# A change to a kernel

A Trainium2 kernel in Tile for eight cores. Each change is traced through the code before it is run; then its result is given, and at the end why.

## The inputs

From the reference program:

~~~python
D_MODEL = 1024
BATCH = 1
SEQ = 1024
DEPTH = 1
DEC_BATCH = 1
DEC_SEQ = 1024
PAST_LEN = 128
D_MIX = D_MODEL
MLA_HEADS = 4
NOPE_DIM = 128
ROPE_DIM = 64
V_DIM = 128
QK_DIM = NOPE_DIM + ROPE_DIM
Q_LORA = 256
KV_LORA = 128
ROPE_THETA = 10000.0
Q_BLOCK = 128
MLA_WIDTH = MLA_HEADS * V_DIM
FOURIER_WIDTH = D_MIX - MLA_WIDTH
F_GROUPS = 8
F_GROUP_DIM = FOURIER_WIDTH // F_GROUPS
D_IN = Q_LORA + KV_LORA + ROPE_DIM + FOURIER_WIDTH
D_FF = int(math.ceil(8 * D_MODEL / 3 / 256) * 256)
N_MOD = 6
EPS = 1e-6
kernel_name = "hybrid_mla_fnet_adaln_encoder"
_drawn_inputs = setup_float32
def setup_float32(seed: int = 0) -> dict:
    key = jax.random.key(0)
    ks = jax.random.split(key, 24)
    f32 = jnp.float32
    def nrm(k, shape, fan_in, mult=1.0):
        return jax.random.normal(k, shape, f32) * (mult * fan_in ** -0.5)
    def gain(k, shape):
        return 1.0 + 0.05 * jax.random.normal(k, shape, f32)
    return {
        "x_prompt": jax.random.normal(ks[0], (BATCH, SEQ, D_MODEL), f32),
        "x_sample": jax.random.normal(ks[1], (DEC_BATCH, DEC_SEQ, D_MODEL), f32),
        "c_prompt": jax.random.normal(ks[2], (BATCH, D_MODEL), f32),
        "c_sample": jax.random.normal(ks[3], (DEC_BATCH, D_MODEL), f32),
        "w_ada": nrm(ks[4], (DEPTH, D_MODEL, N_MOD * D_MODEL), D_MODEL, 0.5),
        "b_ada": 0.02 * jax.random.normal(ks[5], (DEPTH, N_MOD * D_MODEL), f32),
        "g_mix": gain(ks[6], (DEPTH, D_MODEL)),
        "w_in": nrm(ks[7], (DEPTH, D_MODEL, D_IN), D_MODEL),
        "g_q_lat": gain(ks[8], (DEPTH, Q_LORA)),
        "w_uq": nrm(ks[9], (DEPTH, Q_LORA, MLA_HEADS * QK_DIM), Q_LORA),
        "g_kv_lat": gain(ks[10], (DEPTH, KV_LORA)),
        "w_ukv": nrm(ks[11], (DEPTH, KV_LORA, MLA_HEADS * (NOPE_DIM + V_DIM)), KV_LORA),
        "w_four": nrm(ks[12], (DEPTH, F_GROUPS, F_GROUP_DIM, F_GROUP_DIM), F_GROUP_DIM),
        "w_out": nrm(ks[13], (DEPTH, D_MIX, D_MODEL), D_MIX),
        "g_ffn": gain(ks[14], (DEPTH, D_MODEL)),
        "w_gate": nrm(ks[15], (DEPTH, D_MODEL, D_FF), D_MODEL),
        "w_up": nrm(ks[16], (DEPTH, D_MODEL, D_FF), D_MODEL),
        "w_down": nrm(ks[17], (DEPTH, D_FF, D_MODEL), D_FF),
        "g_final": gain(ks[18], (D_MODEL,)),
    }
def setup_float32(seed=0):
    import zlib
    import numpy as np
    out = dict(_drawn_inputs(seed))
    spreads = {}
    factors = {'b_ada': 2.799,
     'g_mix': 6.41,
     'g_q_lat': 8.0,
     'w_uq': 3.144,
     'g_kv_lat': 8.0,
     'g_ffn': 3.898}
    for name, (base, spread) in spreads.items():
        noise = np.random.default_rng([zlib.crc32(name.encode()), seed]).standard_normal(out[name].shape)
        drawn = base * np.exp(spread * noise) if base else spread * noise
        out[name] = __import__('jax').numpy.asarray(drawn.astype(out[name].dtype))
    for name, factor in factors.items():
        out[name] = (out[name] * factor).astype(out[name].dtype)
    return out
def setup_inputs():
    return {k: jnp.asarray(v).astype(jnp.bfloat16) for k, v in setup_float32(0).items()}
~~~

## The kernel

This version passes the check below. Parts that the changes do not touch are left out, as marked.

~~~python
import math
import ml_dtypes
import numpy as np
import concourse.bass as bass
import concourse.tile as tile
from concourse import mybir
from concourse.libnrt import PhysicalAddress, get_dma_mask_from_physical, logical_to_physical_core_id
BF = mybir.dt.bfloat16
F32 = mybir.dt.float32
H = mybir.dt.float16
I32 = mybir.dt.int32
AF = mybir.ActivationFunctionType
ALU = mybir.AluOpType
AX = mybir.AxisListType
EPS = 1e-6
GROUP = [list(range(8))]
ALL8 = ("core_a", "core_b", "hbm")
NF = 22
SC = 1.0 / math.sqrt(192.0)
def input_shard_spec():
    return {
        "x_prompt": (None, ALL8, None),
        "x_sample": (None, ALL8, None),
        "c_prompt": (None, ALL8),
        "c_sample": (None, ALL8),
        "w_ada": (None, ALL8, None),
        "w_four": (None, ("core_b", "hbm"), None, None),
    }
def _consts():
# ... lines 30 to 35 left out
    to = two_pi * np.outer(n, ko)
    tab = np.concatenate([np.cos(te), np.sin(te)[:, :256], np.cos(to), np.sin(to)], axis=1)
    tab = np.concatenate([tab, np.zeros((512, 1))], axis=1)
    tab = tab.reshape(4, 128, 1026).transpose(1, 0, 2)
# ... lines 40 to 60 left out
        tab=np.ascontiguousarray(tab).astype(np.float16),
# ... lines 62 to 64 left out
def kernel(tc, ins, outs):
    nc = tc.nc
    K = {k: nc.inline_tensor(v, name="cst_" + k) for k, v in _consts().items()}
    V, A, G, T = nc.vector, nc.scalar, nc.gpsimd, nc.tensor
    KB = 1024
    with tc.sbuf_pool(name="sb", bufs=1) as sb, \
            tc.sbuf_pool(name="wk", bufs=2) as wk, \
            tc.sbuf_pool(name="mm", bufs=1) as mm, \
            tc.tile_pool(name="dr", bufs=1, space=bass.MemoryType.DRAM) as dr, \
            tc.psum_pool(name="psa", bufs=2) as psa, \
            tc.psum_pool(name="psb", bufs=4) as psb:
        def big():
            return psa.tile([128, 1024], F32, name="big", tag="big")
        def small(shape=(128, 512), dt=F32):
            return psb.tile(list(shape), dt, name="small", tag="small")
        size_of = {BF: 2, H: 2, F32: 4}
        cur = [0]
        def at(off, name, shape, dt):
            n = size_of[dt]
            for d in shape[1:]:
                n *= d
            cur[0] = off + (n + 31) // 32 * 32
            return mm.tile(list(shape), dt, name=name, offset=off)
        def nxt(name, shape, dt):
            return at(cur[0], name, shape, dt)
        wada = at(32 * KB, "wada", [128, 6144], BF)
        hT = at(44 * KB, "hT", [128, 8, 2, 128], H)
        win = at(16 * KB, "win", [128, 8, 960], BF)
# ... lines 93 to 104 left out
        tab = at(64 * KB, "tab", [128, 4, 1026], H)
# ... lines 106 to 108 left out
        fs = nxt("fs", [128, 8, 128], H)
        fa = nxt("fa", [128, 8, 128], H)
        uv = nxt("uv", [128, 2, 4, 128], H)
        pq = nxt("pq", [128, 2, 514], H)
        ys = nxt("ys", [128, 8, 128], H)
# ... lines 114 to 116 left out
        abm = nxt("abm", [128, 3, 128], H)
        cs = nxt("cs", [128, 3, 128], H)
        assert cur[0] <= 92 * KB, cur[0]
        vta = at(92 * KB, "vta", [128, 8, 256], H)
        wk_s = at(100 * KB, "wk_s", [128, 4, 256], H)
        qab = nxt("qab", [128, 4, 2, 128], H)
        qpe = nxt("qpe", [128, 2, 2, 128], H)
        ya = nxt("ya", [128, 8, 128], H)
        qsw = nxt("qsw", [128, 2, 2, 128], H)
        assert cur[0] <= 108 * KB, cur[0]
        wout = at(108 * KB, "wout", [128, 8, 1024], BF)
# ... lines 128 to 131 left out
        PE_, SP_ = mybir.EngineType.PE, mybir.EngineType.SP
        order_cm = tc.manual_schedule(engines={PE_, SP_, mybir.EngineType.DVE, mybir.EngineType.Activation})
        order_cm.__enter__()
        def after(ins, dep):
            tc.add_manual_dep(ins.ins, dep.ins.name, mybir.DependencyInfo(mybir.DependencyClass.Sync, mybir.DependencyReason.DATA), reason="paced load")
            return ins
        pool_last = [None]
        def pool_chain(ins):
            if pool_last[0] is not None:
                tc.add_manual_dep(ins.ins, pool_last[0].ins.name, mybir.DependencyInfo(mybir.DependencyClass.NoSync, mybir.DependencyReason.DATA), reason="pool order")
            pool_last[0] = ins
            return ins
        def marker():
            t = wk.tile([1, 8], F32, name="mark", tag="mark", bufs=8)
            return pool_chain(G.memset(t[:], 0.0))
        def exchange(dst, src, pat, stream):
            with tc.collective(replica_groups=GROUP, shared_outs=[dst], sems=1, stream=stream) as cx:
                inc = cx.remote_dma_broadcast_einops(dst, src, remote_sem=cx.sems[0], **{pat[0]: pat[1]})
                cx.wait_inc(cx.sems[0], inc, acquire=[dst])
            pool_chain(cx.last_trigger)
            return marker()
        def rroot2(ss, n):
            ms = wk.tile([128, 1], F32, name="ms", tag="ms1", bufs=4)
            r = wk.tile([128, 1], F32, name="r", tag="r1", bufs=4)
            add = ss[:, 0:1]
            for j in range(1, ss.shape[1] - 1):
                t = wk.tile([128, 1], F32, name="msp", tag="msp", bufs=4)
                pool_chain(G.tensor_tensor(t[:], add, ss[:, j:j + 1], ALU.add))
                add = t[:]
            pool_chain(G.tensor_scalar(ms[:], ss[:, ss.shape[1] - 1:], add, n * EPS, ALU.add, ALU.add))
            pool_chain(G.tensor_tensor(r[:], ms[:], nhalf[:, 0:1], ALU.pow))
            return r
        def rroot(ss, n, width):
            r = wk.tile([128, width], F32, name="r", tag=f"r{width}", bufs=4)
            ms = wk.tile([128, width], F32, name="ms", tag=f"ms{width}", bufs=4)
            pool_chain(G.tensor_scalar(ms[:], ss, n * EPS, None, ALU.add))
            pool_chain(G.tensor_tensor(r[:], ms[:], nhalf[:, 0:width], ALU.pow))
            return r
        c2 = sb.tile([128, 2], BF, name="c2")
        nc.sync.dma_start(c2[:, 0:1], ins["c_prompt"][:].rearrange("o p -> p o"))
        nc.scalar.dma_start(c2[:, 1:2], ins["c_sample"][:].rearrange("o p -> p o"))
        ids = sb.tile([128, 256], H, name="ids")
        idb, idt = ids[:, 0:128].bitcast(BF), ids[:, 128:256]
        nhalf = sb.tile([128, 2], F32, name="nhalf")
        V.memset(nhalf[:], -0.5)
        V.memset(stg[:], 0.0)
        V.memset(pq[:, 1, 512:514], 0.0)
        V.memset(w4[:], 0.0)
        for lo in range(0, 2048, 1024):
            nc.sync.dma_start(wada[:, lo:lo + 1024], ins["w_ada"][0][:, lo:lo + 1024])
        nc.sync.dma_start(xs[:, 0, :], ins["x_prompt"][0])
        nc.sync.dma_start(ids[:], K["ident"][:])
# ... lines 184 to 188 left out
        for row, nm, nr in ((0, "g_mix", 8), (19, "b_ada", 48), (18, "g_kv_lat", 1), (8, "g_ffn", 8), (16, "g_q_lat", 2)):
# ... lines 190 to 193 left out
        warm = sb.tile([1, 8], F32, name="warm")
        V.memset(warm[:], 0.0)
        A.activation(warm[:], warm[:], AF.Tanh)
        wsrc = ins["w_in"][0].rearrange("(k p) f -> p k f", p=128)
        def load_win(lo, hi, step):
            return [nc.sync.dma_start(win[:, k:k + step, lo:hi], wsrc[:, k:k + step, lo:hi]) for k in range(0, 8, step)]
        th = sb.tile([128, 2], F32, name="th")
        A.activation(th[:], c2[:], AF.Tanh, scale=0.5)
        scv = sb.tile([128, 2], H, name="scv")
        V.scalar_tensor_tensor(scv[:], th[:], 1.0, c2[:], ALU.add, ALU.mult)
        def matvec_psum(cts):
            p = small((128, 2 * len(cts)))
            for i, ct in enumerate(cts):
                T.matmul(p[:, 2 * i:2 * i + 2], lhsT=wada[:, ct * 128:(ct + 1) * 128], rhs=scv[:], start=True, stop=True)
            return p
        def matvec_copy(p, nm):
            m = sb.tile([128, p.shape[1]], F32, name=nm)
            V.tensor_scalar(m[:], p[:], 0.5, None, ALU.mult)
            return m
        def gather_cols(m):
            allm = sb.tile([128, 8, m.shape[1]], F32, name="all" + m.name)
            trig = exchange(allm[:], m[:], ("repeat", "R p f -> S p R f"), m.name)
            return allm, trig
        def total(allm):
            s = sb.tile([128, allm.shape[2] // 2, 2], F32, name="sum" + allm.name)
            V.tensor_reduce(s[:].rearrange("p a b -> p (a b)"), allm[:].rearrange("p r f -> p f r"), AX.X, ALU.add)
            return s
        def dummy(n):
            p = small()
            for _ in range(n):
                T.matmul(p[:], lhsT=idt, rhs=wada[:, 0:512], start=True, stop=True)
        ssx = sb.tile([128, 2], F32, name="ssx")
        rx = []
        def x_scale(s):
            jnk = wk.tile([128, 1024], BF, name="jnk", tag="jnk", bufs=1)
            A.activation(jnk[:], xs[:, s, :], AF.Square, accum_out=ssx[:, s:s + 1])
            rx.append(rroot(ssx[:, s:s + 1], 1024.0, 1))
# ... lines 231 to 235 left out
        for lo in (3072, 4096, 2048, 5120):
# ... lines 237 to 251 left out
        def finish_mod(s, bcols, gcol, nm):
            sh = sb.tile([128, 16, 2], F32, name="mb" + nm)
            V.tensor_tensor(sh[:], s[:], bcols.unsqueeze(2).to_broadcast([128, 16, 2]), ALU.add)
            a = sb.tile([128, 8, 2], F32, name="a" + nm)
            V.scalar_tensor_tensor(a[:], sh[:, 8:16, :], 1.0, gcol.unsqueeze(2).to_broadcast([128, 8, 2]), ALU.add, ALU.mult)
            return a, sh
        def x_scaled(s):
            xn = wk.tile([128, 1024], H, name="xn", tag="xn")
            V.tensor_scalar(xn[:], xs[:, s, :], rx[s][:], 32.0, ALU.mult, ALU.mult)
            return xn
        def x_turn(xn):
            p = small((128, 8, 128), H)
            for k in range(8):
                T.transpose(p[:, k, :], xn[:, k * 128:(k + 1) * 128], idt)
            return p
# ... lines 267 to 269 left out
        colv = sb.tile([128, 128], F32, name="colv")
# ... lines 271 to 289 left out
        gqs = sb.tile([128, 2], F32, name="gqs")
        V.tensor_scalar(gqs[:], gq, 16.0 * SC, None, ALU.mult)
        zkv = small((128, 2, 192))
        for s in range(2):
            for k in range(8):
                T.matmul(zkv[:, s, :], lhsT=hT[:, k, s, :], rhs=win[:, k, 256:448], start=(k == 0), stop=(k == 7))
        ssk = sb.tile([128, 2], F32, name="ssk")
        for s in range(2):
            jnk = wk.tile([128, 1024], BF, name="jnk", tag="jnk", bufs=1)
            A.activation(jnk[:, 0:128], zkv[:, s, 0:128], AF.Square, accum_out=ssk[:, s:s + 1])
        rkv = rroot(ssk[:], 128.0, 2)
        def zf(s):
            p = small()
            for k in range(8):
                T.matmul(p[:], lhsT=hT[:, k, s, :], rhs=win[:, k, 448:960], start=(k == 0), stop=(k == 7))
            dst = fs[:, 4 * s:4 * s + 4, :].rearrange("p a b -> p (a b)")
            if s == 0:
                A.activation(dst, p[:], AF.Copy)
            else:
                V.tensor_copy(dst, p[:])
        zq = small((128, 2, 256))
        for s in range(2):
            for k in range(8):
                T.matmul(zq[:, s, :], lhsT=hT[:, k, s, :], rhs=win[:, k, 0:256], start=(k == 0), stop=(k == 7))
        V.tensor_tensor(kt1[:], zkv[:, :, 128:192], rk[:, 0:64].unsqueeze(1).to_broadcast([128, 2, 64]), ALU.mult)
        V.tensor_tensor(kt2[:, :, 0:32], zkv[:, :, 160:192], rk[:, 64:96].unsqueeze(1).to_broadcast([128, 2, 32]), ALU.mult)
        V.tensor_tensor(kt2[:, :, 32:64], zkv[:, :, 128:160], rk[:, 96:128].unsqueeze(1).to_broadcast([128, 2, 32]), ALU.mult)
        for d in range(2):
            V.tensor_tensor(kvn[:, 1, :, d * 64:d * 64 + 64], kt1[:], kt2[:], ALU.add)
        for s in range(2):
            V.tensor_scalar(kvn[:, 0, s, :], zkv[:, s, 0:128], rkv[:, s:s + 1], math.sqrt(128.0), ALU.mult, ALU.mult)
# ... lines 321 to 330 left out
        ssq = sb.tile([128, 2], F32, name="ssq")
        for s in range(2):
            jnk = wk.tile([128, 1024], BF, name="jnk", tag="jnk", bufs=1)
            A.activation(jnk[:, 0:256], zq[:, s, :], AF.Square, accum_out=ssq[:, s:s + 1])
        rq_ = rroot(ssq[:], 256.0, 2)
        kvT_p = small((128, 4, 128), H)
        for s in range(2):
            for j in range(2):
                T.transpose(kvT_p[:, 2 * s + j, :], kvn[:, j, s, :], idt)
        V.tensor_copy(kvs[:], kvT_p[:].rearrange("p a b -> p (a b)"))
        trigk = exchange(kva[:], kvs[:], ("repeat", "R p f -> S p R f"), "kva")
        kv4 = kva[:].rearrange("p r (a b) -> p r a b", a=4)
        zf(0)
        for hp in range(2):
            p2 = small((128, 2, 2, 128))
            for i in range(2):
                for k in range(2):
                    T.matmul(p2[:, k, i, :], lhsT=tr[hp][:, 2 * i + k, :], rhs=tr[hp][:, 4 + i, :], start=True, stop=True)
            A.activation(amat[:, :, 2 * hp:2 * hp + 2, :], p2[:], AF.Copy)
        for s in range(2):
            V.tensor_scalar(qn[:, s, :], zq[:, s, :], rq_[:, s:s + 1], None, ALU.mult)
        exchange(vta[:], kvn[:, 0].rearrange("p s f -> p (s f)"), ("repeat", "R p f -> S p R f"), "vta")
        qT_p = small((128, 2, 2, 128), H)
        for s in range(2):
            for k in range(2):
# ... lines 356 to 360 left out
        all2, _ = gather_cols(m2)
# ... lines 362 to 389 left out
        x2 = sb.tile([128, 2, 1024], F32, name="x2")
        h2T = sb.tile([128, 8, 2, 128], H, name="h2T")
        aT = sb.tile([128, NF, 2, 128], BF, name="aT")
        gab = sb.tile([128, 2, 2, 1024], H, name="gab")
        sps = {}
        prs, pts, rls, ons = {}, {}, {}, [None, None]
        def scores(u):
            s, h = divmod(u, 4)
            sp = big()
            bp = 64 * (h % 2)
            for half in range(2):
                T.matmul(sp[:, half * 512:(half + 1) * 512], lhsT=qab[:, h, s, :], rhs=kv4[:, 4 * half:4 * half + 4, 2 * s, :], start=True, stop=False)
            for half in range(2):
                lo = bp if u < 2 else 64 * half
                q = qpe if lo == bp else qsw
                T.matmul(sp[:, half * 512:(half + 1) * 512], lhsT=q[lo:lo + 64, h // 2, s, :], rhs=kv4[lo:lo + 64, 4 * half:4 * half + 4, 2 * s + 1, :], start=False, stop=True)
            sps[u] = sp
        def soft(u):
            sp = sps[u]
            nb = wk.tile([128, 1], F32, name="nb", tag="nb", bufs=4)
            V.tensor_reduce(nb[:], sp[:], AX.X, ALU.max, negate=True)
            pr = wk.tile([128, 1024], H, name="pr", tag="pr", bufs=2)
            ls = wk.tile([128, 1], F32, name="ls", tag="ls", bufs=8)
            A.activation(pr[:], sp[:], AF.Exp, bias=nb[:], accum_out=ls[:])
            prs[u] = pr
            rls[u] = ls
        def transposes(u):
            tp = small((128, 8, 128), H)
            for r in range(8):
                T.transpose(tp[:, r, :], prs[u][:, r * 128:(r + 1) * 128], idt)
            pt = wk.tile([128, 8, 128], H, name="pt", tag="pt", bufs=2)
            if u % 2 == 0:
                V.tensor_copy(pt[:], tp[:])
            else:
                A.activation(pt[:], tp[:], AF.Copy)
            pts[u] = pt
        def pv(u):
            s, h = divmod(u, 4)
            if h == 0:
                ons[s] = wk.tile([128, 4, 128], H, name="on", tag="on", bufs=2)
            o = small((128, 128))
            for r in range(8):
                T.matmul(o[:], lhsT=pts[u][:, r, :], rhs=vta[:, r, s * 128:(s + 1) * 128], start=(r == 0), stop=(r == 7))
            rl = wk.tile([128, 1], F32, name="rl", tag="rl", bufs=4)
            V.reciprocal(rl[:], rls[u][:])
            V.tensor_scalar(ons[s][:, h, :], o[:], rl[:], None, ALU.mult)
        yTs, oTs = [None, None], [None, None]
        def turn(s):
            p = small((128, 4, 128), H)
            for h in range(4):
                T.transpose(p[:, h, :], ons[s][:, h, :], idt)
            oTs[s] = wk.tile([128, 4, 128], H, name="oT", tag="oT", bufs=2)
            V.tensor_copy(oTs[s][:], p[:])
        def values(s):
            p = small((128, 4, 128))
            for h in range(4):
                T.matmul(p[:, h, :], lhsT=wk_s[:, h, 128:256], rhs=oTs[s][:, h, :], start=True, stop=True)
            yT = wk.tile([128, 4, 128], H, name="yT", tag="yT", bufs=2)
            A.activation(yT[:], p[:], AF.Copy)
            yTs[s] = yT
        ss2 = [sb.tile([128, 2], F32, name=f"ss2{s}") for s in range(2)]
        def project(s, half):
            o = small()
            c = slice(half * 512, (half + 1) * 512)
            for k in range(8):
                lh = ya[:, 4 * s + k, :] if k < 4 else yTs[s][:, k - 4, :]
                kk = k + 4 if k < 4 else k - 4
                T.matmul(o[:], lhsT=lh, rhs=wout[:, kk, c], start=(k == 0), stop=(k == 7))
            V.tensor_tensor(x2[:, s, c], o[:], gab[:, 0, s, c], ALU.mult)
            V.tensor_tensor(x2[:, s, c], x2[:, s, c], xs[:, s, c], ALU.add)
            jnk = wk.tile([128, 1024], BF, name="jnk", tag="jnk", bufs=1)
            A.activation(jnk[:, 0:512], x2[:, s, c], AF.Square, accum_out=ss2[s][:, half:half + 1])
        xns = [None, None]
        def norm2_x(s):
            r2 = rroot2(ss2[s][:], 1024.0)
            xns[s] = wk.tile([128, 1024], H, name="xn", tag="xn")
            V.tensor_scalar(xns[s][:], x2[:, s, :], r2[:], 32.0, ALU.mult, ALU.mult)
        def norm2(s):
            xn = xns[s]
            for half in range(2):
                p = small((128, 4, 128), H)
                for j in range(4):
                    k = 4 * half + j
                    T.transpose(p[:, j, :], xn[:, k * 128:(k + 1) * 128], idt)
                for j in range(4):
                    k = 4 * half + j
                    if half == 0:
                        A.activation(h2T[:, k, s, :], p[:, j, :], AF.Identity, scale=a2[:, k, s:s + 1], bias=b2[:, k, s:s + 1])
                    else:
                        V.tensor_scalar(h2T[:, k, s, :], p[:, j, :], a2[:, k, s:s + 1], b2[:, k, s:s + 1], ALU.mult, ALU.add)
        def fourier_a():
            for (src, lo, n, dst) in (
                (0, 0, 257, pq[:, 0, 0:514:2]),
                (0, 257, 256, pq[:, 1, 0:512:2]),
                (1, 513, 256, pq[:, 0, 1:512:2]),
                (1, 769, 256, pq[:, 1, 1:512:2]),
            ):
                p = small()
                for j in range(4):
                    T.matmul(p[:, 0:n], lhsT=uv[:, src, j, :], rhs=tab[:, j, lo:lo + n], start=(j == 0), stop=(j == 3))
                if src == 0:
                    A.activation(dst, p[:, 0:n], AF.Copy)
                else:
                    V.tensor_copy(dst, p[:, 0:n])
        def fourier_b():
            for half in range(2):
                p = small()
                if half == 0:
                    rp, rs_ = pq[:, 0, 0:512], pq[:, 1, 0:512]
                else:
                    rp, rs_ = pq[:, 0, 512:0:-1], pq[:, 1, 512:0:-1]
                T.matmul(p[:], lhsT=abm[:, 0, :], rhs=rp, start=True, stop=False)
                T.matmul(p[:], lhsT=abm[:, 2 if half == 0 else 1, :], rhs=rs_, start=False, stop=True)
                A.activation(ys[:, 4 * half:4 * half + 4, :].rearrange("p a b -> p (a b)"), p[:], AF.Copy)
            trigy = exchange(ya[:], ys[:], ("rearrange", "R p S f -> S p R f"), "ya")
        NCH = 11
        gsrc = ins["w_gate"][0].rearrange("(k p) f -> p k f", p=128)
        usrc = ins["w_up"][0].rearrange("(k p) f -> p k f", p=128)
        wd = [None] * NF
        def load_wd(lo, hi):
            for f in range(lo, hi):
                wd[f] = mm.tile([128, 1024], BF, name=f"wd{f}", offset=(88 + 2 * f) * KB)
                for h in range(2):
                    nc.sync.dma_start(wd[f][:, h * 512:(h + 1) * 512], ins["w_down"][0, f * 128:(f + 1) * 128, h * 512:(h + 1) * 512])
        sgs = {}
        def ffn_in(s, f0, wi):
            n = min(4, NF - f0)
            p = small()
            for i in range(n):
                for k in range(8):
                    T.matmul(p[:, i * 128:(i + 1) * 128], lhsT=gu[(f0 + i) // 2][:, wi, k, ((f0 + i) % 2) * 128:((f0 + i) % 2 + 1) * 128], rhs=h2T[:, k, s, :], start=(k == 0), stop=(k == 7))
            return p, n * 128
        def gate(s, f0):
            gp, w = ffn_in(s, f0, 0)
            t = wk.tile([128, 512], F32, name="tg", tag="tg")
            A.activation(t[:, 0:w], gp[:, 0:w], AF.Tanh, scale=0.5)
            sg = wk.tile([128, 512], H, name="sg", tag="sg")
            V.scalar_tensor_tensor(sg[:, 0:w], t[:, 0:w], 1.0, gp[:, 0:w], ALU.add, ALU.mult)
            sgs[s, f0] = sg
        def up(s, f0):
            p, w = ffn_in(s, f0, 1)
            V.tensor_tensor(aT[:, f0:f0 + w // 128, s, :], sgs[s, f0][:, 0:w].rearrange("p (a b) -> p a b", b=128), p[:, 0:w].rearrange("p (a b) -> p a b", b=128), ALU.mult)
        def gate_up(s, f0):
            gate(s, f0)
            up(s, f0)
        def finish2():
            mb = sb.tile([128, 32, 2], F32, name="mb2")
            mf = mb[:].rearrange("p a b -> p (a b)")
            h4 = sb.tile([128, 4, 64], F32, name="h4")
            pool_chain(G.tensor_tensor(h4[:], all2[:, 0:4, :], all2[:, 4:8, :], ALU.add))
            pool_chain(G.tensor_tensor(h4[:, 0:2], h4[:, 0:2, :], h4[:, 2:4, :], ALU.add))
            pool_chain(G.tensor_tensor(mf, h4[:, 0, :], h4[:, 1, :], ALU.add))
            pool_chain(G.tensor_tensor(mb[:], mb[:], bada[:, 16:48].unsqueeze(2).to_broadcast([128, 32, 2]), ALU.add))
            a = sb.tile([128, 8, 2], F32, name="a2")
            gac = sb.tile([128, 2, 2, 8], H, name="gac")
            pool_chain(G.tensor_copy(gac[:, 0], mb[:, 0:8, :].rearrange("p c s -> p s c")))
            pool_chain(G.tensor_scalar(gac[:, 1], mb[:, 24:32, :].rearrange("p c s -> p s c"), 0.5, None, ALU.mult))
            pool_chain(G.tensor_tensor(a[:], mb[:, 16:24, :], gffn.unsqueeze(2).to_broadcast([128, 8, 2]), ALU.mult))
            pool_chain(G.tensor_tensor(a[:], a[:], gffn.unsqueeze(2).to_broadcast([128, 8, 2]), ALU.add))
            return a, mb[:, 8:16, :], gac
        def gate_rows(gac):
            p = small((32, 128), H)
            T.transpose(p[:], gac[:].rearrange("p i s c -> p (i s c)"), idt)
            gr = sb.tile([32, 128], H, name="gr")
            V.tensor_copy(gr[:], p[:])
            gd = dr.tile([32, 128], H, name="gd")
            pool_chain(G.dma_start(gd[:], gr[:]))
            for i in range(2):
                row = gd[16 * i:16 * i + 16, :].rearrange("a b -> (a b)").rearrange("(o d) -> o d", o=1)
                pool_chain(G.dma_start(gab[:, i].rearrange("p s d -> p (s d)"), row.to_broadcast([128, 2048])))
        scores(0)
        scores(1)
        soft(0)
        soft(1)
        zf(1)
        exchange(fa[:], fs[:], ("rearrange", "R p S f -> S p R f"), "fa")
        transposes(0)
        scores(2)
        a2, b2, gac = finish2()
        soft(2)
        transposes(1)
        pv(0)
        scores(3)
        pv(1)
        soft(3)
        gate_rows(gac)
        V.tensor_tensor(uv[:, 0], fa[:, 0:4, :], fa[:, 4:8, :], ALU.add)
        V.tensor_tensor(uv[:, 1], fa[:, 0:4, :], fa[:, 4:8, :], ALU.subtract)
        transposes(2)
        scores(4)
        fourier_a()
        soft(4)
        transposes(3)
        pv(2)
        scores(5)
        soft(5)
        fourier_b()
        gu = [mm.tile([128, 2, 8, 256], BF, name=f"gu{j}", offset=8 * KB * j) for j in range(NCH)]
        for j in range(NCH):
            for i, sr in enumerate((gsrc, usrc)):
                for k in range(0, 8, 2):
                    nc.sync.dma_start(gu[j][:, i, k:k + 2, :], sr[:, k:k + 2, j * 256:(j + 1) * 256])
        pv(3)
        transposes(4)
        scores(6)
        turn(0)
        soft(6)
        pv(4)
        values(0)
        transposes(5)
        scores(7)
        pv(5)
        soft(7)
        project(0, 0)
        transposes(6)
        project(0, 1)
        pv(6)
        transposes(7)
        norm2_x(0)
        pv(7)
        turn(1)
        values(1)
        project(1, 0)
        norm2(0)
        project(1, 1)
        gate(0, 0)
        up(0, 0)
        norm2_x(1)
        gate(0, 4)
        norm2(1)
        up(0, 4)
        gate_up(0, 8)
        for f0 in range(12, NF, 4):
            gate_up(0, f0)
        load_wd(0, NF)
        gfin = sb.tile([128, 1024], BF, name="gfin")
        nc.sync.dma_start(gfin[:], ins["g_final"][:].rearrange("(o d) -> o d", o=1).to_broadcast([128, 1024]))
        for f0 in range(0, NF, 4):
            gate_up(1, f0)
        gf32 = sb.tile([128, 1024], BF, name="gf32")
        V.tensor_scalar(gf32[:], gfin[:], 32.0, None, ALU.mult)
        NOUT = 4
        def deliver(fo, yo, nm):
# ... lines 633 to 649 left out
        for s in range(2):
            fo = mm.tile([128, NOUT, 8, 1024 // NOUT], BF, name=f"fo{s}", offset=16 * KB * s)
            pool_chain(G.memset(fo[:].rearrange("p q r f -> p (q r f)"), 0.0))
            fos.append(fo)
        PIECES = ((0, 512), (512, 384), (896, 128))
        def down(s):
            ss = wk.tile([128, 3], F32, name="ss3", tag="ss3")
            xg = mm.tile([128, 1024], F32, name=f"xg{s}", offset=132 * KB)
            for i, (lo, w) in enumerate(PIECES):
# ... lines 659 to 662 left out
                t = wk.tile([128, 512], F32, name="tm", tag="tg")
                V.tensor_tensor(t[:, 0:w], o[:, 0:w], gab[:, 1, s, c], ALU.mult)
                V.tensor_tensor(x2[:, s, c], t[:, 0:w], x2[:, s, c], ALU.add)
                jnk = wk.tile([128, 1024], BF, name="jnk", tag="jnk", bufs=1)
# ... lines 667 to 669 left out
            yo = wk.tile([128, 1024], BF, name="yo", tag="xn")
# ... lines 671 to 681 left out
~~~

## The check

Each version is built for the chip and then run in the instruction-level simulator with its race detector on. The run must end, and the outputs must be finite and agree with the reference within bounds. A version can fail by a data race, a semaphore race, a deadlock, NaN or inf, wrong values, a read of memory that it has not written, or a refusal by the build. The simulator fills memory that was never written with NaN and refuses most reads of bytes that still belong to an earlier tile. Tile gives a tile its slot at its first write; tiles of one tag take their slots in the order in which the code first writes them, while other ready work may be reordered; a deadlock over slots is found when the kernel is built. The race detector takes semaphore waits and drains, with what follows from them, as order. Queue order serves between TensorE's matmuls and transposes, except in the row-tile case below; on another engine it does not order a compute instruction's write after an earlier compute instruction's read, whatever the distance. It also counts as data races, when nothing orders them, two engines on one PSUM bank and 32-partition quadrant, reads included; two matmuls from different row tiles of one tiling mode into one bank and quadrant; and two Pool instructions in which different Q7 cores both read or both write the same 16 partitions, the cores being counted from each operand's start partition. A wait on an engine's compute instruction covers its earlier compute instructions. Most reads of SBUF or PSUM bytes last written under another tensor's name are refused, padding included.

## Change 1, to the kernel above

~~~diff
--- before.py
+++ after.py
@@ -17,6 +17,7 @@
 ALL8 = ("core_a", "core_b", "hbm")
 NF = 22
 SC = 1.0 / math.sqrt(192.0)
+ON_ACT = ('C0', 'C3', 'C4', 'C5', 'fc0', 'fc2', 'fc3', 'hh01', 'yc0', 'ys0', 'ys1', 'zfc0')
 def input_shard_spec():
     return {
         "x_prompt": (None, ALL8, None),
@@ -167,6 +168,11 @@
             pool_chain(G.tensor_scalar(ms[:], ss, n * EPS, None, ALU.add))
             pool_chain(G.tensor_tensor(r[:], ms[:], nhalf[:, 0:width], ALU.pow))
             return r
+        def copy(n, dst, src):
+            if n in ON_ACT:
+                A.activation(dst, src, AF.Copy)
+            else:
+                V.tensor_copy(dst, src)
         c2 = sb.tile([128, 2], BF, name="c2")
         nc.sync.dma_start(c2[:, 0:1], ins["c_prompt"][:].rearrange("o p -> p o"))
         nc.scalar.dma_start(c2[:, 1:2], ins["c_sample"][:].rearrange("o p -> p o"))
@@ -298,15 +304,13 @@
             jnk = wk.tile([128, 1024], BF, name="jnk", tag="jnk", bufs=1)
             A.activation(jnk[:, 0:128], zkv[:, s, 0:128], AF.Square, accum_out=ssk[:, s:s + 1])
         rkv = rroot(ssk[:], 128.0, 2)
+        zfp = {}
         def zf(s):
-            p = small()
+            zfp[s] = small()
             for k in range(8):
-                T.matmul(p[:], lhsT=hT[:, k, s, :], rhs=win[:, k, 448:960], start=(k == 0), stop=(k == 7))
-            dst = fs[:, 4 * s:4 * s + 4, :].rearrange("p a b -> p (a b)")
-            if s == 0:
-                A.activation(dst, p[:], AF.Copy)
-            else:
-                V.tensor_copy(dst, p[:])
+                T.matmul(zfp[s][:], lhsT=hT[:, k, s, :], rhs=win[:, k, 448:960], start=(k == 0), stop=(k == 7))
+        def zf_copy(s):
+            copy(f"zfc{s}", fs[:, 4 * s:4 * s + 4, :].rearrange("p a b -> p (a b)"), zfp[s][:])
         zq = small((128, 2, 256))
         for s in range(2):
             for k in range(8):
@@ -341,6 +345,7 @@
         trigk = exchange(kva[:], kvs[:], ("repeat", "R p f -> S p R f"), "kva")
         kv4 = kva[:].rearrange("p r (a b) -> p r a b", a=4)
         zf(0)
+        zf_copy(0)
         for hp in range(2):
             p2 = small((128, 2, 2, 128))
             for i in range(2):
@@ -404,59 +409,66 @@
                 q = qpe if lo == bp else qsw
                 T.matmul(sp[:, half * 512:(half + 1) * 512], lhsT=q[lo:lo + 64, h // 2, s, :], rhs=kv4[lo:lo + 64, 4 * half:4 * half + 4, 2 * s + 1, :], start=False, stop=True)
             sps[u] = sp
-        def soft(u):
-            sp = sps[u]
-            nb = wk.tile([128, 1], F32, name="nb", tag="nb", bufs=4)
-            V.tensor_reduce(nb[:], sp[:], AX.X, ALU.max, negate=True)
-            pr = wk.tile([128, 1024], H, name="pr", tag="pr", bufs=2)
-            ls = wk.tile([128, 1], F32, name="ls", tag="ls", bufs=8)
-            A.activation(pr[:], sp[:], AF.Exp, bias=nb[:], accum_out=ls[:])
-            prs[u] = pr
-            rls[u] = ls
+        nbs, tps, pvs = {}, {}, {}
+        def maxes(u):
+            nbs[u] = wk.tile([128, 1], F32, name="nb", tag="nb", bufs=8)
+            V.tensor_reduce(nbs[u][:], sps[u][:], AX.X, ALU.max, negate=True)
+        def exps(u):
+            prs[u] = wk.tile([128, 1024], H, name="pr", tag="pr", bufs=2)
+            rls[u] = wk.tile([128, 1], F32, name="ls", tag="ls", bufs=8)
+            A.activation(prs[u][:], sps[u][:], AF.Exp, bias=nbs[u][:], accum_out=rls[u][:])
         def transposes(u):
-            tp = small((128, 8, 128), H)
+            tps[u] = small((128, 8, 128), H)
             for r in range(8):
-                T.transpose(tp[:, r, :], prs[u][:, r * 128:(r + 1) * 128], idt)
-            pt = wk.tile([128, 8, 128], H, name="pt", tag="pt", bufs=2)
-            if u % 2 == 0:
-                V.tensor_copy(pt[:], tp[:])
-            else:
-                A.activation(pt[:], tp[:], AF.Copy)
-            pts[u] = pt
+                T.transpose(tps[u][:, r, :], prs[u][:, r * 128:(r + 1) * 128], idt)
+        def copies(u):
+            pts[u] = wk.tile([128, 8, 128], H, name="pt", tag="pt", bufs=2)
+            copy(f"C{u}", pts[u][:], tps[u][:])
         def pv(u):
+            s = u // 4
+            pvs[u] = small((128, 128))
+            for r in range(8):
+                T.matmul(pvs[u][:], lhsT=pts[u][:, r, :], rhs=vta[:, r, s * 128:(s + 1) * 128], start=(r == 0), stop=(r == 7))
+        def scaled(u):
             s, h = divmod(u, 4)
-            if h == 0:
+            if ons[s] is None:
                 ons[s] = wk.tile([128, 4, 128], H, name="on", tag="on", bufs=2)
-            o = small((128, 128))
-            for r in range(8):
-                T.matmul(o[:], lhsT=pts[u][:, r, :], rhs=vta[:, r, s * 128:(s + 1) * 128], start=(r == 0), stop=(r == 7))
             rl = wk.tile([128, 1], F32, name="rl", tag="rl", bufs=4)
             V.reciprocal(rl[:], rls[u][:])
-            V.tensor_scalar(ons[s][:, h, :], o[:], rl[:], None, ALU.mult)
+            V.tensor_scalar(ons[s][:, h, :], pvs[u][:], rl[:], None, ALU.mult)
         yTs, oTs = [None, None], [None, None]
+        pp = {}
         def turn(s):
-            p = small((128, 4, 128), H)
+            pp["tu", s] = small((128, 4, 128), H)
             for h in range(4):
-                T.transpose(p[:, h, :], ons[s][:, h, :], idt)
+                T.transpose(pp["tu", s][:, h, :], ons[s][:, h, :], idt)
+        def turn_copy(s):
             oTs[s] = wk.tile([128, 4, 128], H, name="oT", tag="oT", bufs=2)
-            V.tensor_copy(oTs[s][:], p[:])
+            copy(f"oc{s}", oTs[s][:], pp["tu", s][:])
         def values(s):
-            p = small((128, 4, 128))
+            pp["va", s] = small((128, 4, 128))
             for h in range(4):
-                T.matmul(p[:, h, :], lhsT=wk_s[:, h, 128:256], rhs=oTs[s][:, h, :], start=True, stop=True)
-            yT = wk.tile([128, 4, 128], H, name="yT", tag="yT", bufs=2)
-            A.activation(yT[:], p[:], AF.Copy)
-            yTs[s] = yT
+                T.matmul(pp["va", s][:, h, :], lhsT=wk_s[:, h, 128:256], rhs=oTs[s][:, h, :], start=True, stop=True)
+        def values_copy(s):
+            yTs[s] = wk.tile([128, 4, 128], H, name="yT", tag="yT", bufs=2)
+            copy(f"yc{s}", yTs[s][:], pp["va", s][:])
         ss2 = [sb.tile([128, 2], F32, name=f"ss2{s}") for s in range(2)]
-        def project(s, half):
-            o = small()
+        def project(s, half, part):
             c = slice(half * 512, (half + 1) * 512)
-            for k in range(8):
-                lh = ya[:, 4 * s + k, :] if k < 4 else yTs[s][:, k - 4, :]
-                kk = k + 4 if k < 4 else k - 4
-                T.matmul(o[:], lhsT=lh, rhs=wout[:, kk, c], start=(k == 0), stop=(k == 7))
-            V.tensor_tensor(x2[:, s, c], o[:], gab[:, 0, s, c], ALU.mult)
+            if part == 0:
+                pp["o", s, half] = small()
+            o = pp["o", s, half]
+            for k in range(4):
+                lh, kk = (ya[:, 4 * s + k, :], k + 4) if part == 0 else (yTs[s][:, k, :], k)
+                T.matmul(o[:], lhsT=lh, rhs=wout[:, kk, c], start=(part == 0 and k == 0), stop=(part == 1 and k == 3))
+        def gated(s, half):
+            c = slice(half * 512, (half + 1) * 512)
+            V.tensor_tensor(x2[:, s, c], pp["o", s, half][:], gab[:, 0, s, c], ALU.mult)
+        def residual(s, half):
+            c = slice(half * 512, (half + 1) * 512)
             V.tensor_tensor(x2[:, s, c], x2[:, s, c], xs[:, s, c], ALU.add)
+        def squares(s, half):
+            c = slice(half * 512, (half + 1) * 512)
             jnk = wk.tile([128, 1024], BF, name="jnk", tag="jnk", bufs=1)
             A.activation(jnk[:, 0:512], x2[:, s, c], AF.Square, accum_out=ss2[s][:, half:half + 1])
         xns = [None, None]
@@ -464,44 +476,45 @@
             r2 = rroot2(ss2[s][:], 1024.0)
             xns[s] = wk.tile([128, 1024], H, name="xn", tag="xn")
             V.tensor_scalar(xns[s][:], x2[:, s, :], r2[:], 32.0, ALU.mult, ALU.mult)
-        def norm2(s):
-            xn = xns[s]
-            for half in range(2):
-                p = small((128, 4, 128), H)
-                for j in range(4):
-                    k = 4 * half + j
-                    T.transpose(p[:, j, :], xn[:, k * 128:(k + 1) * 128], idt)
-                for j in range(4):
-                    k = 4 * half + j
-                    if half == 0:
-                        A.activation(h2T[:, k, s, :], p[:, j, :], AF.Identity, scale=a2[:, k, s:s + 1], bias=b2[:, k, s:s + 1])
-                    else:
-                        V.tensor_scalar(h2T[:, k, s, :], p[:, j, :], a2[:, k, s:s + 1], b2[:, k, s:s + 1], ALU.mult, ALU.add)
-        def fourier_a():
-            for (src, lo, n, dst) in (
-                (0, 0, 257, pq[:, 0, 0:514:2]),
-                (0, 257, 256, pq[:, 1, 0:512:2]),
-                (1, 513, 256, pq[:, 0, 1:512:2]),
-                (1, 769, 256, pq[:, 1, 1:512:2]),
-            ):
-                p = small()
-                for j in range(4):
-                    T.matmul(p[:, 0:n], lhsT=uv[:, src, j, :], rhs=tab[:, j, lo:lo + n], start=(j == 0), stop=(j == 3))
-                if src == 0:
-                    A.activation(dst, p[:, 0:n], AF.Copy)
+        def norm2_t(s, half):
+            pp["nt", s, half] = small((128, 4, 128), H)
+            for j in range(4):
+                k = 4 * half + j
+                T.transpose(pp["nt", s, half][:, j, :], xns[s][:, k * 128:(k + 1) * 128], idt)
+        def norm2_h(s, half):
+            p = pp["nt", s, half]
+            for j in range(4):
+                k = 4 * half + j
+                if f"hh{s}{half}" in ON_ACT:
+                    A.activation(h2T[:, k, s, :], p[:, j, :], AF.Identity, scale=a2[:, k, s:s + 1], bias=b2[:, k, s:s + 1])
                 else:
-                    V.tensor_copy(dst, p[:, 0:n])
-        def fourier_b():
-            for half in range(2):
-                p = small()
-                if half == 0:
-                    rp, rs_ = pq[:, 0, 0:512], pq[:, 1, 0:512]
-                else:
-                    rp, rs_ = pq[:, 0, 512:0:-1], pq[:, 1, 512:0:-1]
-                T.matmul(p[:], lhsT=abm[:, 0, :], rhs=rp, start=True, stop=False)
-                T.matmul(p[:], lhsT=abm[:, 2 if half == 0 else 1, :], rhs=rs_, start=False, stop=True)
-                A.activation(ys[:, 4 * half:4 * half + 4, :].rearrange("p a b -> p (a b)"), p[:], AF.Copy)
-            trigy = exchange(ya[:], ys[:], ("rearrange", "R p S f -> S p R f"), "ya")
+                    V.tensor_scalar(h2T[:, k, s, :], p[:, j, :], a2[:, k, s:s + 1], b2[:, k, s:s + 1], ALU.mult, ALU.add)
+        DFT = (
+            (0, 0, 257, pq[:, 0, 0:514:2]),
+            (0, 257, 256, pq[:, 1, 0:512:2]),
+            (1, 513, 256, pq[:, 0, 1:512:2]),
+            (1, 769, 256, pq[:, 1, 1:512:2]),
+        )
+        def half_sums(i):
+            V.tensor_tensor(uv[:, i], fa[:, 0:4, :], fa[:, 4:8, :], (ALU.add, ALU.subtract)[i])
+        def fourier_a(i):
+            src, lo, n, _ = DFT[i]
+            p = pp["fa", i] = small()
+            for j in range(4):
+                T.matmul(p[:, 0:n], lhsT=uv[:, src, j, :], rhs=tab[:, j, lo:lo + n], start=(j == 0), stop=(j == 3))
+        def fourier_ac(i):
+            _, _, n, dst = DFT[i]
+            copy(f"fc{i}", dst, pp["fa", i][:, 0:n])
+        def fourier_b(half):
+            p = pp["fb", half] = small()
+            if half == 0:
+                rp, rs_ = pq[:, 0, 0:512], pq[:, 1, 0:512]
+            else:
+                rp, rs_ = pq[:, 0, 512:0:-1], pq[:, 1, 512:0:-1]
+            T.matmul(p[:], lhsT=abm[:, 0, :], rhs=rp, start=True, stop=False)
+            T.matmul(p[:], lhsT=abm[:, 2 if half == 0 else 1, :], rhs=rs_, start=False, stop=True)
+        def fourier_bc(half):
+            copy(f"ys{half}", ys[:, 4 * half:4 * half + 4, :].rearrange("p a b -> p (a b)"), pp["fb", half][:])
         NCH = 11
         gsrc = ins["w_gate"][0].rearrange("(k p) f -> p k f", p=128)
         usrc = ins["w_up"][0].rearrange("(k p) f -> p k f", p=128)
@@ -511,7 +524,7 @@
                 wd[f] = mm.tile([128, 1024], BF, name=f"wd{f}", offset=(88 + 2 * f) * KB)
                 for h in range(2):
                     nc.sync.dma_start(wd[f][:, h * 512:(h + 1) * 512], ins["w_down"][0, f * 128:(f + 1) * 128, h * 512:(h + 1) * 512])
-        sgs = {}
+        sgs, gps, ups, tgs = {}, {}, {}, {}
         def ffn_in(s, f0, wi):
             n = min(4, NF - f0)
             p = small()
@@ -519,19 +532,27 @@
                 for k in range(8):
                     T.matmul(p[:, i * 128:(i + 1) * 128], lhsT=gu[(f0 + i) // 2][:, wi, k, ((f0 + i) % 2) * 128:((f0 + i) % 2 + 1) * 128], rhs=h2T[:, k, s, :], start=(k == 0), stop=(k == 7))
             return p, n * 128
+        def gate_t(s, f0):
+            gp, w = gps[s, f0]
+            t = tgs[s, f0] = wk.tile([128, 512], F32, name="tg", tag="tg")
+            A.activation(t[:, 0:w], gp[:, 0:w], AF.Tanh, scale=0.5)
+        def gate_s(s, f0):
+            gp, w = gps[s, f0]
+            sgs[s, f0] = wk.tile([128, 512], H, name="sg", tag="sg")
+            V.scalar_tensor_tensor(sgs[s, f0][:, 0:w], tgs[s, f0][:, 0:w], 1.0, gp[:, 0:w], ALU.add, ALU.mult)
         def gate(s, f0):
-            gp, w = ffn_in(s, f0, 0)
-            t = wk.tile([128, 512], F32, name="tg", tag="tg")
-            A.activation(t[:, 0:w], gp[:, 0:w], AF.Tanh, scale=0.5)
-            sg = wk.tile([128, 512], H, name="sg", tag="sg")
-            V.scalar_tensor_tensor(sg[:, 0:w], t[:, 0:w], 1.0, gp[:, 0:w], ALU.add, ALU.mult)
-            sgs[s, f0] = sg
+            gps[s, f0] = ffn_in(s, f0, 0)
         def up(s, f0):
-            p, w = ffn_in(s, f0, 1)
+            ups[s, f0] = ffn_in(s, f0, 1)
+        def act(s, f0):
+            p, w = ups[s, f0]
             V.tensor_tensor(aT[:, f0:f0 + w // 128, s, :], sgs[s, f0][:, 0:w].rearrange("p (a b) -> p a b", b=128), p[:, 0:w].rearrange("p (a b) -> p a b", b=128), ALU.mult)
         def gate_up(s, f0):
             gate(s, f0)
+            gate_t(s, f0)
+            gate_s(s, f0)
             up(s, f0)
+            act(s, f0)
         def finish2():
             mb = sb.tile([128, 32, 2], F32, name="mb2")
             mf = mb[:].rearrange("p a b -> p (a b)")
@@ -548,77 +569,161 @@
             pool_chain(G.tensor_tensor(a[:], a[:], gffn.unsqueeze(2).to_broadcast([128, 8, 2]), ALU.add))
             return a, mb[:, 8:16, :], gac
         def gate_rows(gac):
-            p = small((32, 128), H)
+            p = pp["gt"] = small((32, 128), H)
             T.transpose(p[:], gac[:].rearrange("p i s c -> p (i s c)"), idt)
+        def gate_rows_out():
             gr = sb.tile([32, 128], H, name="gr")
-            V.tensor_copy(gr[:], p[:])
+            copy("gc", gr[:], pp["gt"][:])
             gd = dr.tile([32, 128], H, name="gd")
             pool_chain(G.dma_start(gd[:], gr[:]))
-            for i in range(2):
-                row = gd[16 * i:16 * i + 16, :].rearrange("a b -> (a b)").rearrange("(o d) -> o d", o=1)
-                pool_chain(G.dma_start(gab[:, i].rearrange("p s d -> p (s d)"), row.to_broadcast([128, 2048])))
+            gate_row(gd, 0)
+            return gd
+        def gate_row(gd, i):
+            row = gd[16 * i:16 * i + 16, :].rearrange("a b -> (a b)").rearrange("(o d) -> o d", o=1)
+            pool_chain(G.dma_start(gab[:, i].rearrange("p s d -> p (s d)"), row.to_broadcast([128, 2048])))
+        gu = {j: mm.tile([128, 2, 8, 256], BF, name=f"gu{j}", offset=8 * KB * j) for j in range(2)}
+        for j in range(2):
+            for i, sr in enumerate((gsrc, usrc)):
+                for k in range(0, 8, 2):
+                    d = nc.sync.dma_start(gu[j][:, i, k:k + 2, :], sr[:, k:k + 2, j * 256:(j + 1) * 256])
         scores(0)
         scores(1)
-        soft(0)
-        soft(1)
+        maxes(0)
+        exps(0)
         zf(1)
+        scores(2)
+        transposes(0)
+        maxes(1)
+        exps(1)
+        transposes(1)
+        scores(3)
+        zf_copy(1)
         exchange(fa[:], fs[:], ("rearrange", "R p S f -> S p R f"), "fa")
-        transposes(0)
-        scores(2)
         a2, b2, gac = finish2()
-        soft(2)
-        transposes(1)
+        maxes(2)
+        copies(1)
+        copies(0)
+        maxes(3)
+        exps(2)
         pv(0)
-        scores(3)
         pv(1)
-        soft(3)
+        transposes(2)
+        scaled(0)
+        half_sums(0)
+        half_sums(1)
+        scores(4)
+        scaled(1)
+        exps(3)
+        fourier_a(1)
+        transposes(3)
+        copies(2)
+        copies(3)
+        fourier_ac(1)
         gate_rows(gac)
-        V.tensor_tensor(uv[:, 0], fa[:, 0:4, :], fa[:, 4:8, :], ALU.add)
-        V.tensor_tensor(uv[:, 1], fa[:, 0:4, :], fa[:, 4:8, :], ALU.subtract)
-        transposes(2)
-        scores(4)
-        fourier_a()
-        soft(4)
-        transposes(3)
+        fourier_a(2)
+        fourier_a(0)
+        gd = gate_rows_out()
+        fourier_ac(2)
+        fourier_ac(0)
+        fourier_a(3)
+        scores(5)
+        maxes(4)
+        fourier_ac(3)
+        fourier_b(0)
+        pv(3)
+        exps(4)
         pv(2)
-        scores(5)
-        soft(5)
-        fourier_b()
-        gu = [mm.tile([128, 2, 8, 256], BF, name=f"gu{j}", offset=8 * KB * j) for j in range(NCH)]
-        for j in range(NCH):
+        maxes(5)
+        fourier_b(1)
+        fourier_bc(0)
+        transposes(4)
+        scaled(3)
+        exps(5)
+        scores(7)
+        transposes(5)
+        scaled(2)
+        turn(0)
+        maxes(7)
+        fourier_bc(1)
+        trigy = exchange(ya[:], ys[:], ("rearrange", "R p S f -> S p R f"), "ya")
+        gu.update({j: mm.tile([128, 2, 8, 256], BF, name=f"gu{j}", offset=8 * KB * j) for j in range(2, NCH)})
+        for j in range(2, NCH):
             for i, sr in enumerate((gsrc, usrc)):
                 for k in range(0, 8, 2):
-                    nc.sync.dma_start(gu[j][:, i, k:k + 2, :], sr[:, k:k + 2, j * 256:(j + 1) * 256])
-        pv(3)
-        transposes(4)
+                    d = nc.sync.dma_start(gu[j][:, i, k:k + 2, :], sr[:, k:k + 2, j * 256:(j + 1) * 256])
+                    if i + k == 0 and j == 2:
+                        after(d, trigy)
+        copies(4)
+        pv(4)
+        turn_copy(0)
+        scaled(4)
+        copies(5)
+        exps(7)
         scores(6)
-        turn(0)
-        soft(6)
-        pv(4)
+        pv(5)
+        maxes(6)
         values(0)
-        transposes(5)
-        scores(7)
-        pv(5)
-        soft(7)
-        project(0, 0)
+        transposes(7)
+        values_copy(0)
+        copies(7)
+        exps(6)
+        scaled(5)
+        project(0, 0, 0)
+        project(0, 0, 1)
         transposes(6)
-        project(0, 1)
+        gated(0, 0)
+        project(0, 1, 0)
+        residual(0, 0)
+        squares(0, 0)
+        project(0, 1, 1)
+        pv(7)
+        copies(6)
         pv(6)
-        transposes(7)
+        gated(0, 1)
+        scaled(7)
+        scaled(6)
+        residual(0, 1)
+        squares(0, 1)
+        turn(1)
+        turn_copy(1)
+        values(1)
+        values_copy(1)
+        project(1, 1, 0)
         norm2_x(0)
-        pv(7)
-        turn(1)
-        values(1)
-        project(1, 0)
-        norm2(0)
-        project(1, 1)
+        project(1, 1, 1)
+        norm2_t(0, 0)
+        norm2_t(0, 1)
+        norm2_h(0, 0)
+        project(1, 0, 0)
+        norm2_h(0, 1)
+        project(1, 0, 1)
+        gated(1, 1)
         gate(0, 0)
+        residual(1, 1)
+        squares(1, 1)
+        gated(1, 0)
+        residual(1, 0)
+        squares(1, 0)
+        gate_t(0, 0)
         up(0, 0)
+        gate_s(0, 0)
         norm2_x(1)
         gate(0, 4)
-        norm2(1)
+        act(0, 0)
         up(0, 4)
-        gate_up(0, 8)
+        gate_row(gd, 1)
+        gate_t(0, 4)
+        gate_s(0, 4)
+        norm2_t(1, 1)
+        gate(0, 8)
+        act(0, 4)
+        norm2_t(1, 0)
+        norm2_h(1, 1)
+        gate_t(0, 8)
+        norm2_h(1, 0)
+        up(0, 8)
+        gate_s(0, 8)
+        act(0, 8)
         for f0 in range(12, NF, 4):
             gate_up(0, f0)
         load_wd(0, NF)
~~~

### Trace

1. Hunks, in order.
 - ON_ACT: a tuple of twelve names.
 - `copy(n, dst, src)`: ScalarE Copy or VectorE `tensor_copy`, chosen by name.
 - `zf` split: matmuls into `zfp[s]` (tag small), copy to `fs` in `zf_copy`.
 - `zf_copy(0)` follows `zf(0)` at once.
 - Attention helpers split into `maxes`, `exps`, `transposes`, `copies`, `pv`, `scaled`, `turn`, `turn_copy`, `values`, `values_copy`; `nb` goes from 4 to 8 bufs; `project` is in two parts of four matmuls.
 - `norm2` split into `norm2_t` and `norm2_h`; `fourier_a` and `fourier_b` split per piece; the `ya` exchange moves to the main sequence.
 - FFN helpers split; `gu` is now a dict.
 - `gate_rows` split; the `gab[:, 1]` DMA is issued later.
 - `gu0` and `gu1` (bytes 0 to 16 KB) load before `scores(0)`; the rest load after `trigy`.
 - The main sequence is reordered, with head 7 before head 6.

2. Does the order on each engine follow the text? `manual_schedule(engines={PE_, SP_, DVE, Activation})` fixes those four, and `pool_chain` fixes the order of the Pool instructions passed to it. A cycle over slots therefore needs a slot whose freeing read depends on a later instruction; a read written before its producer would be a fault of its own. Both are tested below.

3. Tag big, 2 bufs. First writes run 0,1,2,3,4,5,7,6. `scores(2)` needs tile 0 free: `maxes(0)` and `exps(0)` precede it. `scores(3)` has `maxes(1)` and `exps(1)` before it. `scores(4)` follows `exps(2)`; `scores(5)` follows `exps(3)`; `scores(7)` follows `exps(4)`; `scores(6)` follows `exps(5)`. Every freeing read is earlier.

4. Tag pr, 2 bufs. `exps(2)` needs `transposes(0)`, present; 3 needs 1; 4 needs `transposes(2)`; 5 needs `transposes(3)`; 7 needs `transposes(4)`; 6 needs `transposes(5)`. All are written earlier.

5. Tag pt, 2 bufs, first written 1,0,2,3,4,5,7,6. `copies(2)` and `copies(3)` need the slots that `pv(0)` and `pv(1)` free; both stand before them. `copies(4)` needs a slot freed by `pv(3)` or `pv(2)`, which both stand well before. `copies(5)` needs the other of those slots; `copies(7)` needs `pv(4)`; `copies(6)` needs `pv(5)`. No loop.

6. Tag small, 4 bufs, the tightest. Start: zfp1, tps0, tps1 live (3). `zf_copy(1)`, `copies(1)`, `copies(0)` free them. pvs0, pvs1, tps2 (3); the `scaled` calls leave tps2. fa1, tps3 (3); the copies leave 0. gt, fa2, fa0 (3), freed; fa3, freed by `fourier_ac(3)`.
 Middle: fb0, pvs3, pvs2, fb1 make 4. `transposes(4)` needs one: `fourier_bc(0)` precedes it. `transposes(5)` needs another: `scaled(3)` precedes it. `turn(0)` needs a third: `scaled(2)` precedes it. `pv(4)` then has `fourier_bc(1)` and `copies(4)` before it.

7. Small, later part. pvs5, va0, tps7 (3), freed; o00, tps6, then o01 with tps6, pvs7, pvs6 at most 3. tu1 and va1 are each freed at once. o11, nt00, nt01 (3); `norm2_h(0, 0)` precedes o10. g00 after `gated(1, 1)`; g04, u04, nt11, g08, nt10 stay at 3 or below. Even a strict rotation by four holds: for example g08 takes u00's place after `act(0, 0)`, and u08 takes u04's after `act(0, 4)`. Closed.

8. Other tags. tg: `gate_t(0, 8)` needs tile (0,0), read by `gate_s(0, 0)` earlier. sg: `gate_s(0, 8)` needs `act(0, 0)`, earlier. xn: two tiles in the norm2 stage, their transposes before `yo`. nb and ls have 8 bufs for 8 heads. on: created once per s, because `if ons[s] is None` covers `scaled(0)` and `scaled(4)`.

9. Is each read after its write? `turn(0)` follows `scaled` 0,1,3,2; `turn(1)` follows 4,5,7,6. `values_copy(0)` precedes `project(0, 0, 1)`; the `ya` exchange precedes every `project`. `norm2_x(0)` follows both `squares(0, *)`; `norm2_x(1)` follows `squares(1, 1)` and `squares(1, 0)`. `gate(0, 0)` follows both `norm2_h(0, *)`; the s=1 gates follow both `norm2_h(1, *)`. `half_sums` precede all `fourier_a`.

10. pq. `fourier_b(0)` reads columns 0 to 511 of both planes. fc1, fc2, fc0, fc3 all stand before it. For half 1, index `512:0:-1` includes column 512: fc0's step-2 write over 0:514 covers plane 0, and `V.memset(pq[:, 1, 512:514], 0.0)` covers plane 1. Both engines write interleaved elements, which are disjoint addresses. Closed.

11. Split accumulation in `project`: `start=(part == 0 and k == 0)` and `stop=(part == 1 and k == 3)`. Other PE work may stand between the parts; does it clear the partial sum? By the Trainium skill's PSUM page a `first_mm` clears bits over the whole bank and the written quadrants, but only its own bank. Each small tile is a bank, and o stays live until `gated`. The k mapping is the old one: `kk = k + 4` for ya, `k` for yT.

12. Bank conflicts. `exps` reads sp on ScalarE after `maxes` on VectorE, through `bias=nbs[u]`. `gate_s` follows `gate_t` through `tgs`. Row tiles in `scores`: the two K=64 matmuls go to different halves of sp, thus different banks, and the slot's next user waits for `exps`. Big 2×2 plus small 4 gives 8 banks, unchanged.

13. Operand rules. The new copies read PSUM and write SBUF, on ScalarE or VectorE; fp16 reads are allowed. `hh01` uses Identity with pointer scale and bias, the form used before for half 0. GpSimd gets no PSUM operand.

14. Early `gu0` and `gu1`. Printed tiles in 0 to 16 KB: none (win begins at 16 KB, wada at 32, hT at 44). Some placements are left out. Would a late-read tenant there cause a cycle? The loads would wait on its readers; their first user is `gate(0, 0)`, and before it on PE stands all of `project` and `scores`. The SP queue behind `gu0` holds later weights, then the `g_final` load and the output stores. `gu2` overlaps win, whose last read, in `zf(1)`, is earlier.

15. `after(d, trigy)`: `exchange` returns `marker()`, which returns the memset instruction, so `dep.ins.name` exists. The marker waits for nothing that SP loads later. No cycle. The remaining dict entries exist before `gate(0, 4)`.

16. `gate_row(gd, 1)` goes on the Pool chain after the second `rroot2`. It writes `gab[:, 1]`, read only in `down`, later. `gated` reads `gab[:, 0]`, whose DMA is issued in `gate_rows_out`. Tile's dependencies order both. Space grows by four `nb` slots only.

17. Weighing: no fault found. The riskiest new access is `transposes(5)` taking a small slot with four tiles live; `scaled(3)`, written just before, closes it. The residue is the left-out placement in 0 to 16 KB. The forecast is a pass.

Verdict before the run: it passes the check (chance of passing: 88 in 100).

### Result

The version passed the check.

## Why change 1 passed

A near version deadlocked:

~~~text
concourse.bass_interp.DeadlockException: Deadlock detected!
Tile sg_1272 (needed by I-1273, InstTensorScalarPtr from kernel.py::542) is waiting for a slot of tag 'sg' (without tag= or offset=, a tile's tag is its name) of pool 'wk' (bufs=2); all of that tag's slots are held by sg_1232, sg_1270.
Tile fo0_1981 (needed by I-1982, InstMemset from kernel.py::757) is waiting for a slot of tag 'offset=0 bytes=16384 bufs=1 align_bytes=32' of pool 'mm' (bufs=1); live tiles on the bytes of that tag's free slots: gu0_552, gu1_553.
If the tiles on a line above must be live at the same time, raise bufs= for their tag or give some of them another tag.
[cut]
~~~

From that version to this one (the hunks that bear on the fault; 2 others are left out):

~~~diff
--- before.py
+++ after.py
@@ -647,82 +654,75 @@
                     if i + k == 0 and j == 2:
                         after(d, trigy)
-        exps(5)
-        scaled(3)
-        scaled(2)
-        scores(7)
         copies(4)
-        turn(0)
+        pv(4)
+        turn_copy(0)
+        scaled(4)
+        copies(5)
+        exps(7)
         scores(6)
-        turn_copy(0)
+        pv(5)
+        maxes(6)
         values(0)
-        transposes(5)
-        pv(4)
+        transposes(7)
+        values_copy(0)
+        copies(7)
+        exps(6)
+        scaled(5)
+        project(0, 0, 0)
+        project(0, 0, 1)
+        transposes(6)
+        gated(0, 0)
         project(0, 1, 0)
-        maxes(7)
-        values_copy(0)
+        residual(0, 0)
+        squares(0, 0)
         project(0, 1, 1)
-        maxes(6)
-        scaled(4)
+        pv(7)
+        copies(6)
+        pv(6)
         gated(0, 1)
-        exps(7)
-        project(0, 0, 0)
-        exps(6)
+        scaled(7)
+        scaled(6)
         residual(0, 1)
-        project(0, 0, 1)
-        copies(5)
-        gated(0, 0)
-        transposes(6)
-        transposes(7)
-        pv(5)
-        residual(0, 0)
-        copies(7)
         squares(0, 1)
-        copies(6)
-        scaled(5)
-        pv(6)
-        pv(7)
-        squares(0, 0)
-        scaled(6)
-        scaled(7)
-        norm2_x(0)
         turn(1)
         turn_copy(1)
+        values(1)
+        values_copy(1)
+        project(1, 1, 0)
+        norm2_x(0)
+        project(1, 1, 1)
+        norm2_t(0, 0)
         norm2_t(0, 1)
-        norm2_t(0, 0)
-        values(1)
+        norm2_h(0, 0)
+        project(1, 0, 0)
         norm2_h(0, 1)
-        project(1, 0, 0)
-        project(1, 1, 0)
-        norm2_h(0, 0)
-        values_copy(1)
         project(1, 0, 1)
-        project(1, 1, 1)
+        gated(1, 1)
         gate(0, 0)
-        gate(0, 8)
+        residual(1, 1)
+        squares(1, 1)
         gated(1, 0)
-        gated(1, 1)
         residual(1, 0)
-        residual(1, 1)
+        squares(1, 0)
         gate_t(0, 0)
+        up(0, 0)
+        gate_s(0, 0)
+        norm2_x(1)
         gate(0, 4)
-        up(0, 8)
-        squares(1, 1)
-        gate_t(0, 8)
-        gate_s(0, 0)
-        gate_t(0, 4)
+        act(0, 0)
         up(0, 4)
         gate_row(gd, 1)
+        gate_t(0, 4)
+        gate_s(0, 4)
+        norm2_t(1, 1)
+        gate(0, 8)
+        act(0, 4)
+        norm2_t(1, 0)
+        norm2_h(1, 1)
+        gate_t(0, 8)
+        norm2_h(1, 0)
+        up(0, 8)
         gate_s(0, 8)
-        gate_s(0, 4)
         act(0, 8)
-        squares(1, 0)
-        up(0, 0)
-        norm2_x(1)
-        norm2_t(1, 1)
-        act(0, 4)
-        act(0, 0)
-        norm2_h(1, 1)
-        norm2_t(1, 0)
-        norm2_h(1, 0)
         for f0 in range(12, NF, 4):
             gate_up(0, f0)
~~~

The place that the near version breaks is tag `sg`: `bufs` is not given at the tile, so pool `wk` supplies 2 slots, and only `act` reads an `sg` tile. `manual_schedule` lists `mybir.EngineType.DVE`, so the `gate_s` writes and the `act` reads, both on VectorE, run in the written order. Here each `act` stands before the next `gate_s`: `gate_s(0, 0)`, `act(0, 0)`, `gate_s(0, 4)`, `act(0, 4)`, `gate_s(0, 8)`, `act(0, 8)`. One `sg` tile is live at a time.

The near version writes `gate_s(0, 0)`, `gate_s(0, 8)`, `gate_s(0, 4)` and only then `act(0, 8)`. The third write wants a slot that only a later VectorE instruction can free. The message says this: `sg_1272` waits with all slots held by `sg_1232, sg_1270`; by the printed order of the `gate_s` calls these are (0, 4), (0, 0) and (0, 8) in that order. The `fo0_1981` line is a consequence: its bytes are still held by `gu0_552` and `gu1_553`, whose remaining reads likely come behind the block.

The deciding rule, a slot's freeing read must not stand behind the write that needs it on an engine of fixed order, comes from the code and the message. The near version gives no program, so nothing reaches a chip.

The trace in hindsight. The forecast was right. Step 2 states the deciding rule, and step 8 applies it to `sg`: "`gate_s(0, 8)` needs `act(0, 0)`, earlier", which holds; the near version fails in that tag. Recounting steps 3 to 7 gives the same slot orders.

Step 14 is false in "Printed tiles in 0 to 16 KB: none": the printed `fo0` has `offset=16 * KB * s` with s = 0 and 4·8·256·2 = 16384 bytes, so it fills that range. It is written after the gate and up work, so no cycle follows here. Step 14 also rests on left-out placements; the pass shows that they cause no deadlock. Step 17 ranked the `small` slot of `transposes(5)` first rather than `sg`.

To carry over. When a change reorders writes and reads of a two-slot tag on an engine whose order is fixed, list the tag's first writes in code order and check that the read freeing each slot stands before the write that reuses it. Do this for every such tag, not only the PSUM one.
